# A change to a kernel

A Trainium2 kernel in Tile. Each change is traced through the code before it is run; then its result is given, and at the end why.

## The inputs

From the reference program:

~~~python
D_MODEL = 1024
BATCH = 1
SEQ = 512
DEPTH = 2
GRID_W = 64
CTX_LEN = 256
HEAD_DIM = 64
GROUP_W = D_MODEL // 4
N_HEADS = GROUP_W // HEAD_DIM
N_KV_HEADS = N_HEADS // 2
GQ = N_HEADS // N_KV_HEADS
KV_W = N_KV_HEADS * HEAD_DIM
IN_W = 5 * GROUP_W + 2 * (GROUP_W + 2 * KV_W)
SHORT_CONV = 3
CONF_CONV = 31
WINDOW = 128
Q_BLOCK = 128
N_EXPERTS = 16
EXPERT_FF = D_MODEL
CAPACITY_FACTOR = 2
ROPE_THETA = 10000.0
EPS = 1e-6
DEPTH_2 = 1
GDN_HEADS = 4
GDN_HEAD_DIM = 128
GDN_WIDTH = GDN_HEADS * GDN_HEAD_DIM
CONV_WIDTH = 4
CHUNK = 64
SWA_HEADS = 8
SWA_HEAD_DIM = 64
SWA_WIDTH = SWA_HEADS * SWA_HEAD_DIM
DILATED_CONFIGS = ((128, 1), (512, 4), (2048, 16))
BAND_BLOCK = 128
MIX_WIDTH = GDN_WIDTH + SWA_WIDTH
IN_SIZES = (3 * GDN_WIDTH, GDN_WIDTH, GDN_HEADS, GDN_HEADS, SWA_WIDTH, SWA_WIDTH, SWA_WIDTH)
IN_COLS = sum(IN_SIZES)
IN_SPLITS = tuple(int(c) for c in np.cumsum(IN_SIZES)[:-1])
D_FF = 2816
FFN_CONV_WIDTH = 3
RMS_EPS = 1e-6
L2_EPS = 1e-6
def setup_inputs(seed=0):
    out = dict(first_inputs(seed))
    for name, value in second_inputs(seed + 1).items():
        if name != "x":
            out[name + "_2"] = value
    return out
def setup_inputs(seed=0):
    import zlib
    import numpy as np
    out = dict(_drawn_inputs(seed))
    spreads = {}
    factors = {'ada_b': 2.932,
     'norm1_g': 6.313,
     'norm2_g': 6.537,
     'conv_b_b': 64.0,
     'conv_ln_g': 200.0,
     'conv_ln_b': 200.0,
     'sink': 8.0,
     'q_norm_g': 57.565,
     'k_norm_g': 179.969,
     'final_g': 4.461,
     'ln1_2': 3.564,
     'gdn_norm_2': 6.349,
     'ln2_2': 11.122,
     'ln_f_2': 21.485}
    for name, (base, spread) in spreads.items():
        noise = np.random.default_rng([zlib.crc32(name.encode()), seed]).standard_normal(out[name].shape)
        drawn = base * np.exp(spread * noise) if base else spread * noise
        out[name] = __import__('jax').numpy.asarray(drawn.astype(out[name].dtype))
    for name, factor in factors.items():
        out[name] = (out[name] * factor).astype(out[name].dtype)
    return out
~~~

## The kernel

This version passes the check below. Parts that the changes do not touch are left out, as marked.

~~~python
import math
from contextlib import ExitStack, nullcontext
import numpy as np
import concourse.bass as bass
import concourse.tile as tile
from concourse import mybir
F32 = mybir.dt.float32
F32R = mybir.dt.float32r
I32 = mybir.dt.int32
U32 = mybir.dt.uint32
AF = mybir.ActivationFunctionType
OP = mybir.AluOpType
# ... lines 13 to 18 left out
def _tables():
# ... lines 20 to 41 left out
    inv = (f(10000.0) ** (-np.arange(16, dtype=f) / f(16))).astype(f)
    ar = row[:, None] * inv
    ac = col[:, None] * inv
# ... lines 45 to 82 left out
def run_all(*gens):
    live = [[0.0, i, g, 1.0 / n] for i, (g, n) in enumerate(gens)]
    while live:
        x = min(live)
        try:
            next(x[2])
            x[0] += x[3]
        except StopIteration:
            live.remove(x)
def dense_part(g, n):
    for _ in range(n):
        next(g)
        yield
def steps(g, n):
    for _ in range(n):
        if next(g, g) is g:
            return
        yield
# ... lines 101 to 103 left out
def main_kernel(ctx, tc, I, out, stop=None, dbg=None, manual=False):
    nc = tc.nc
    V, A, T, G, SY = nc.vector, nc.scalar, nc.tensor, nc.gpsimd, nc.sync
    if manual:
        ctx.enter_context(tc.manual_schedule())
    def pool(es, name, bufs=1, side="left", space=None):
        kw = {} if space is None else dict(space=space)
        if space is None:
            kw["side"] = side
        return es.enter_context(tc.tile_pool(name=name, bufs=bufs, reuse_waits="tile", **kw))
    cst = pool(ctx, "cst")
    wp = pool(ctx, "wp", 5)
    raws = {}
# ... lines 117 to 122 stand in the diff
    stA = cst.tile([128, 768], F32)
    stB = []
    tab = cst.tile([128, 148], F32)
    cols = cst.tile([128, 4, 128], F32)
    M = [cst.tile([128, 48, 2], F32, name=f"mod{l}") for l in range(2)]
    s2 = cst.tile([128, 8, 32], F32)
    sinkb = cst.tile([128, 8], F32)
    nsink = cst.tile([128, 8], F32)
    ones = cst.tile([128, 128], F32)
    eps = cst.tile([128, 1], F32)
    nsc = cst.tile([128, 1], F32)
# ... lines 134 to 141 stand in the diff
                         .rearrange("(k p) c -> p k c", p=128))
            raws["ada", l, b, hf] = r
    tabL = []
    def tb(n):
        o, w = OFF1[n]
# ... lines 147 to 151 left out
    entry = ExitStack()
    ent = pool(entry, "ent", side="right")
# ... lines 154 to 169 left out
    ada_load(0, 0, ada0[:, 0])
    A.dma_start(xin, I["x"][0].rearrange("(t p) d -> p t d", p=128))
    ada_load(0, 1, ada0[:, 1])
    A.dma_start(cin, I["ctx"][0].rearrange("(t p) d -> p t d", p=128))
    ada_load(0, 2, ada0[:, 2])
    ada_load(0, 3, ada0[:, 3])
# ... lines 176 to 197 left out
    def sq_add(pl, dst, src, n, first, scale=1.0):
        if first:
            A.activation(dst, src, AF.Square, scale=scale)
        else:
            t = pl.tile([128, 512], F32, name="sq")
# ... lines 203 to 215 left out
                         start=(i == 0), stop=(i == len(accs) - 1))
        return st[:, 0:2 * nt:2]
    def bcast_cols(ps, r, t0, n):
        for t in range(n):
            T.transpose(ps[:, t * 128:(t + 1) * 128], r[:, t0 + t:t0 + t + 1].to_broadcast([128, 128]), ident)
# ... lines 221 to 228 stand in the diff
                for i in range(2):
# ... lines 230 to 235 stand in the diff
            p = psp.tile([128, 512], F32, name="misc")
            for j in range(4):
                T.transpose(p[:, 128 * j:128 * j + 128], sb[:, 128 * j:128 * j + 128], ident)
            mm = M[l][:, 4 * b:4 * b + 4, :]
            V.tensor_reduce(mm, p.rearrange("p (j q s) -> p j s q", j=4, q=4)[:, :, 0:2, :], axis=AX.X, op=OP.add)
            V.tensor_tensor(mm, mm, cols[:, g, o + 48 * l + 4 * b:o + 48 * l + 4 * b + 4, None].to_broadcast([128, 4, 2]),
                            op=OP.add)
            yield
    if True:
        with ExitStack() as e0:
            ep = pool(e0, "entp", 2, space=bass.MemoryType.PSUM)
            sqp = pool(e0, "sqe", 4)
            class PE_:
                def tile(self, shape, dt, name, bufs=None):
                    return ep.tile(shape, dt, name="tp", bufs=4)
# ... lines 251 to 258 left out
            ga = ada_gen(0, (0, 1, 2, 3), sqp, pse)
# ... lines 260 to 276 left out
            drain(ga)
        entry.close()
        def norm1(l, srcs, hh, hl, sqp, psp):
# ... lines 280 to 283 left out
            for s, (x, n) in enumerate(srcs):
                o = 512 * s
                with (tc.high_priority(offset=150) if l == 1 and s == 0 else nullcontext()):
# ... lines 287 to 289 left out
                    for k in range(8):
                        t1 = sqp.tile([128, 512], F32, name="sq")
                        V.scalar_tensor_tensor(t1[:, :n], x[:, k, :], a1[:, k, s:s + 1], rb[:, :n], op0=OP.mult, op1=OP.mult)
                        A.activation(hh[:, k, o:o + n], t1[:, :n], AF.Identity, bias=M[l][:, k, s:s + 1])
                        V.scalar_tensor_tensor(hl[:, k, o:o + n], t1[:, :n], M[l][:, k, s:s + 1],
                                               hh[:, k, o:o + n].bitcast(F32), op0=OP.add, op1=OP.subtract)
        def dense(units, hh, hl, dw, dps, la=3):
# ... lines 297 to 301 left out
            def split(i):
                if i < len(units):
                    nk = units[i][4] if len(units[i]) > 3 else 8
                    hi[i] = []
                    for a in range(0, nk, 4):
                        n = min(4, nk - a)
                        wh = dw.tile([128, 4, 128], F32R, name="wh")
                        wl = dw.tile([128, 4, 128], F32R, name="wl")
                        A.activation(wh[:, :n], raw[i][:, a:a + n], AF.Copy)
                        G.tensor_tensor(wl[:, :n], raw[i][:, a:a + n], wh[:, :n].bitcast(F32), op=OP.subtract)
                        hi[i].append((wh, wl))
# ... lines 313 to 316 left out
            for i, u in enumerate(units):
# ... lines 318 to 321 left out
                ws = hi.pop(i)
# ... lines 323 to 328 left out
                for k in range(nk):
                    wh, wl = ws[k // 4]
                    for w, h in ((wh, hh), (wh, hl), (wl, hh)):
# ... lines 332 to 336 left out
                    if k == 3:
                        yield
                yield
# ... lines 340 to 342 left out
                yield
        def colload(src, c0, n=128):
            def f(raw):
                SY.dma_start(raw[:, :, 0:n], src[:, c0:c0 + n].rearrange("(k p) c -> p k c", p=128))
            return f
        def colload2(src, ca, cb):
            def f(raw):
                for h, c in enumerate((ca, cb)):
# ... lines 351 to 357 stand in the diff
            for i, (s, n, mask) in enumerate(segs):
                if mask is not None:
                    ms = P[:, o:o + n]
                    V.tensor_tensor_reduce(out=ms, in0=s[:, :n], in1=mask, op0=OP.add, op1=OP.max,
                                           scale=1.0, scalar=NEG, accum_out=sm[:, i:i + 1])
                    ins.append(ms)
                else:
                    V.tensor_reduce(sm[:, i:i + 1], s[:, :n], axis=AX.X, op=OP.max)
                    ins.append(s[:, :n])
# ... lines 367 to 374 left out
            for i, (s, n, _) in enumerate(segs):
                A.activation(P[:, o:o + n], ins[i], AF.Exp, bias=nb, scale=scale, accum_out=sm[:, 4 + i:5 + i])
# ... lines 377 to 388 left out
            V.tensor_scalar(P[:, :o], P[:, :o], sm[:, 8:9], None, op0=OP.mult)
            return P, o
        def attend(ap, aps, groups, pw=768):
            items = []
            for gr in groups:
                st = {}
                for bi, n in enumerate(gr[1]):
                    items.append((gr, st, bi, n))
            Ps, PTs = {}, {}
            def scores(i, g):
                hd, n = items[i][0][0][g], items[i][3]
                segs = []
                for kT, w, mask in hd["segs"](n):
                    s = aps.tile([128, 512], F32, name="s")
                    T.matmul(s[:, :w], lhsT=hd["q"](n), rhs=kT, start=True, stop=True)
                    segs.append((s, w, mask))
                Ps[i, g] = softmax_rows(ap, segs, pw, hd["scale"](n), hd["nscale"](n), hd["sink"], hd["nsink"])
            def turn(i, g):
                P, w = Ps.pop((i, g))
                nt = w // 128
                PT = []
                for a in range(0, nt, 4):
                    e = min(nt, a + 4)
                    pt = aps.tile([128, 512], F32, name="pt")
                    for t in range(a, e):
                        T.transpose(pt[:, (t - a) * 128:(t - a + 1) * 128], P[:, t * 128:(t + 1) * 128], ident)
                    pb = ap.tile([128, 512], F32, name="PT", bufs=4)
# ... lines 416 to 419 left out
                    PT.append(pb)
# ... lines 421 to 435 left out
            for i in range(len(items) + 1):
                for g in range(2):
                    if i < len(items):
                        scores(i, g)
                        yield
                    if i > 0:
                        turn(i - 1, g)
                        yield
                if i > 0:
                    values(i - 1)
                    yield
        class Psum:
            def __init__(self, pl, bufs, alias={}):
                self.pl, self.bufs, self.alias = pl, bufs, alias
            def tile(self, shape, dt, name, bufs=None):
                name = self.alias.get(name, name)
                return self.pl.tile(shape, dt, name=name, bufs=self.bufs[name])
        def layer(l):
            has = l == 0
            NT = 768 if has else 512
            w_in = I["w_in"][l]
            srcs_kv = [(xT, 512), (xcT, 256)]
            with ExitStack() as es, ExitStack() as er:
                hlp = pool(es, "hlp")
                dw = pool(es, "dw", 3)
                sqp = pool(es, "sqp", 5)
                dp = pool(er, "dp", side="right")
                ap = pool(er, "ap", 2, side="right")
                ps = pool(es, "ps", space=bass.MemoryType.PSUM)
                psp = Psum(ps, {"px": 3, "s": 2, "pt": 1, "misc": 1, "y": 1}, {"pc": "px"})
                hh = hlp.tile([128, 8, 768], F32R)
                hl = hlp.tile([128, 8, 768], F32R)
                norm1(l, srcs_kv, hh, hl, sqp, psp)
                tabl = dp.tile([128, TAB1.shape[1] - 148], F32)
                G.dma_start(tabl, I["tab1"][:, 148:])
                tabL.append(tabl)
# ... lines 472 to 480 left out
                def rope(q, dst):
                    qs = sqp.tile([128, 512], F32, name="sq")
# ... lines 483 to 486 left out
                def ev_rope(dst):
                    def f(px, pc):
                        q = sqp.tile([128, 512], F32, name="sq")
# ... lines 490 to 494 left out
                def head_stats(px, pc, name):
                    nt = 6 if pc is not None else 4
                    sq = [sqp.tile([128, 512], F32, name="sq")]
                    A.activation(sq[0], px, AF.Square)
                    if pc is not None:
                        sq.append(sqp.tile([128, 512], F32, name="sq"))
                        A.activation(sq[1][:, :256], pc, AF.Square)
                    st = psp.tile([128, 512], F32, name="misc")
                    for t in range(nt):
                        T.matmul(st[:, 2 * t:2 * t + 2], lhsT=sq[t // 4][:, (t % 4) * 128:(t % 4 + 1) * 128], rhs=tb("hsel"),
# ... lines 505 to 508 left out
                def ev_dk(px, pc):
# ... lines 510 to 513 left out
                    for i, (p_, t0, n) in enumerate(((px, 0, 4), (pc, 4, 2))):
                        w = n * 128
                        k0 = sqp.tile([128, 512], F32, name="sq")
                        A.activation(k0[:, :w], p_, AF.Copy, scale=kn)
                        rx = sqp.tile([128, 512], F32, name="sq")
# ... lines 519 to 528 left out
                def ev_dq(j):
                    def f(px, pc):
# ... lines 531 to 536 left out
                        q = sqp.tile([128, 512], F32, name="sq")
# ... lines 538 to 542 left out
                def ev_v(dst):
                    def f(px, pc):
                        for p_, t0, n in ((px, 0, 4), (pc, 4, 2)):
                            vt = sqp.tile([128, 512], F32, name="sq")
# ... lines 547 to 555 left out
                ub = dp.tile([128, 2, PW + (PWC if has else 0)], F32)
# ... lines 557 to 569 left out
                def conv31():
                    acc = yT[:, 2:4, :]
                    cb = col("cb")
                    for j in range(2):
                        for o, n, b in ((0, 512, 0), (512, 256, PW))[:2 if has else 1]:
                            for t in range(31):
# ... lines 576 to 583 left out
                                if t % 4 == 3:
                                    yield
                            yield
                    for o, n in ((0, 512), (512, 256))[:2 if has else 1]:
# ... lines 588 to 593 left out
                        yield
                        sq = []
                        for j in range(2):
                            t = sqp.tile([128, 512], F32, name="sq")
                            A.activation(t[:, :n], acc[:, j, o:o + n], AF.Square)
                            sq.append(t)
                        st = psp.tile([128, 512], F32, name="misc")
                        nt = n // 128
                        for t in range(nt):
                            for j in range(2):
                                T.matmul(st[:, 2 * t:2 * t + 2], lhsT=sq[j][:, t * 128:(t + 1) * 128], rhs=ones[:, 0:2],
# ... lines 605 to 609 left out
                        yield
# ... lines 611 to 617 left out
                        yield
                acs = sgm
                uo = {0: 1, 1: 1 + 512 + 2}
                def mk_ua():
                    uab["t"] = dp.tile([128, 2, 514 + (258 if has else 0)], F32, name="ub")
# ... lines 623 to 630 left out
                def ev_ah(j):
                    def f(px, pc):
# ... lines 633 to 639 left out
                        for o, n, b in ((0, 512, 0), (512, 256, 514))[:2 if has else 1]:
# ... lines 641 to 661 left out
                u_kv = [unit("c_k", ev_rope(kTc), 768), unit("d_k", ev_dk, 768),
                        unit("c_v", ev_v(vC), 768), unit("d_v", ev_v(vD), 768)]
                u_q = [qunit("c_q", ev_rope(qC[:, j]), j) for j in range(2)] + \
                      [qunit("d_q", ev_dq(j), j) for j in range(2)]
                u_b = [unit("b_g", ev_bg(j), j=j) for j in range(2)] + [unit("b_v", ev_bv(j), j=j) for j in range(2)]
                u_a = [unit("a_c", ev_ac(j), j=j) for j in range(2)] + [unit("a_h", ev_ah(j), j=j) for j in range(2)] + \
# ... lines 668 to 670 left out
                def att_gen():
                    groups = []
                    for kv in range(2):
                        pr = slice(64 * kv, 64 * kv + 64)
                        hs = []
                        for g in range(2):
                            h = kv * 2 + g
                            def segs(n, pr=pr):
                                if n >= 4:
                                    return [(kTc[pr, 512:768], 256, None)]
                                a, b = max(0, n - 1), min(3, n + 1)
                                m0 = (a - n + 1) * 128
                                w = (b - a + 1) * 128
                                return [(kTc[pr, a * 128:(b + 1) * 128], w, tb("wmask")[:, m0:m0 + w]),
                                        (kTc[pr, 512:768], 256, None)]
                            def vs(n, pr=pr):
                                a, b = max(0, n - 1), min(3, n + 1)
                                ts = [4, 5] if n >= 4 else list(range(a, b + 1)) + [4, 5]
                                return [vC[:, t, pr] for t in ts]
                            hs.append(dict(q=q_of(qC, kv, g), segs=segs, v=vs, scale=lambda n: 0.125,
                                           nscale=lambda n: nsc[:, 0:1],
                                           sink=sinkb[:, 4 * l + h:4 * l + h + 1], nsink=nsink[:, 4 * l + h:4 * l + h + 1]))
                        groups.append((hs, tuple(range(4)), yT[:, 4 + kv, 0:512], 512))
                        if has:
                            groups.append((hs, (4, 5), yT[:, 4 + kv, 512:768], 256))
                        hs = []
                        for g in range(2):
                            def segs(n, pr=pr):
                                if n >= 4:
                                    return [(kTd[pr, 512:768], 256, None)]
                                return [(kTd[pr, 0:512], 512, None), (kTd[pr, 512:768], 256, None)]
                            def vs(n, pr=pr):
                                return [vD[:, t, pr] for t in ([4, 5] if n >= 4 else range(6))]
                            hs.append(dict(q=q_of(qD, kv, g), segs=segs, v=vs,
                                           scale=lambda n, kv=kv, g=g: rq[:, g, n, kv:kv + 1],
                                           nscale=lambda n, kv=kv, g=g: nrq[:, g, n, kv:kv + 1], sink=None, nsink=None))
                        groups.append((hs, tuple(range(4)), yT[:, 6 + kv, 0:512], 512))
                        if has:
                            groups.append((hs, (4, 5), yT[:, 6 + kv, 512:768], 256))
                    yield from attend(ap, psp, groups)
                def rest():
                    yield
                ga = iter(())
                if has:
                    def ada_rest():
# ... lines 716 to 730 stand in the diff
                        V.scalar_tensor_tensor(xT[:, m, :], px, M[l][:, 16 + m, 0:1], xT[:, m, :], op0=OP.mult, op1=OP.add)
                        sq_add(sqp, stA[:, 0:512], xT[:, m, :], 512, m == 0)
                        if pc is not None:
                            V.scalar_tensor_tensor(xcT[:, m, :], pc, M[l][:, 16 + m, 1:2], xcT[:, m, :],
                                                   op0=OP.mult, op1=OP.add)
                            sq_add(sqp, stA[:, 512:768], xcT[:, m, :], 256, m == 0)
                    return f
                drain(dense([(colload(I["w_out"][l], 128 * m), ev_o(m), NT) for m in range(8)], hh, hl, dw, psp))
                return rwp
        def experts(l, rwpA, nA, nB):
            has = l == 0
            NT = 768 if has else 512
            NTT = NT // 128
            srcs = [(xT, 512), (xcT, 256)][:2 if has else 1]
            seq = []
            for e in range(17):
                if e < 16:
                    seq.append(("g", e))
                if e > 0:
                    seq.append(("d", e - 1))
                if e < 16:
                    seq.append(("u", e))
# ... lines 753 to 758 left out
            def wload(n):
                for _ in range(n):
# ... lines 761 to 767 left out
                    elif k == "A":
                        r = rwpA.tile([128, 1024], F32, name="rawA", bufs=nA)
                    else:
                        r = rwpB[0].tile([128, 1024], F32, name="rawB", bufs=nB)
# ... lines 772 to 775 left out
            with ExitStack() as es:
# ... lines 777 to 785 left out
                with ExitStack() as e2:
# ... lines 787 to 799 left out
                    for s, (x, n) in enumerate(srcs):
# ... lines 801 to 803 left out
                        for k in range(8):
                            t1 = sqp.tile([128, 512], F32, name="sq")
# ... lines 806 to 828 left out
                    if has:
                        V.tensor_tensor(cmb[:, 0:2, 32:48], af[:, 4:6], sm[:, 4:6, None].to_broadcast([128, 2, 16]), op=OP.mult)
                    NP = 48 if has else 16
# ... lines 832 to 836 left out
                    for t in range(NTT):
                        ht = sqp.tile([128, 1024], F32, name="ht", bufs=2)
                        for hf in range(2):
                            p = psp.tile([128, 512], F32, name="misc")
                            for k in range(4):
                                T.transpose(p[:, k * 128:(k + 1) * 128], h2[:, hf * 4 + k, t * 128:(t + 1) * 128], ident)
                            A.activation(ht[:, hf * 512:(hf + 1) * 512], p, AF.Copy)
# ... lines 844 to 854 left out
                    if has:
                        V.memset(tg, 0.0)
                        V.memset(ti, 0.0)
                    for dst, src in ((tg, vals), (ti, idx)):
                        V.tensor_copy(dst[0:16].rearrange("p (r c) -> p r c", r=2), src[0:16, None, :].to_broadcast([16, 2, 64]))
                        if has:
# ... lines 861 to 867 left out
                    if has:
# ... lines 869 to 873 left out
                for hf in range(2):
                    V.tensor_copy(tA[0:64, hf, :], tok[0:64, hf:16:2])
                    V.tensor_copy(tA[64:128, hf, :], tok[64:128, 1 - hf:16:2])
                if has:
# ... lines 878 to 882 left out
                NX = 96 if has else 64
# ... lines 884 to 896 left out
                def xpose(e):
                    if e >= 16:
                        return
                    x = xg.pop(e)
                    xt = sp.tile([128, 8, NX], F32, name="xt")
                    for hf in range(2):
                        p = ps.tile([128, 512], F32, name="tr", bufs=2)
                        for k in range(4):
                            T.transpose(p[:, k * NX:(k + 1) * NX], x[:, (hf * 4 + k) * 128:(hf * 4 + k + 1) * 128],
                                        ident[:NX, :NX])
                        A.activation(xt[:, hf * 4:hf * 4 + 4, :].rearrange("p k c -> p (k c)"), p[:, :4 * NX], AF.Copy)
                    xsT[e] = xt
                def prod(px, pc, e, u, w, lx, lc, first, last):
                    for g in range(2):
                        hf = g ^ (e % 2)
                        T.matmul(px[64 * g:64 * g + 64, :], lhsT=lx(u), rhs=w[:, 512 * hf:512 * hf + 512],
                                 start=first, stop=last)
                    if has:
# ... lines 915 to 920 left out
                Y = {}
                def run_gu(w, e, mid):
                    px = ps.tile([128, 512], F32, name=("ax" if w == "g" else "ux"))
                    pc = ps.tile([128, 256], F32, name=("ac" if w == "g" else "uc")) if has else None
                    xt = xsT[e]
                    for u in range(8):
                        r = wt.pop((w, e, u))
# ... lines 928 to 933 left out
                def act(e):
                    ax, ac = acc.pop(("g", e))
                    sa = sp.tile([128, NX * 8], F32, name="sa")
                    A.activation(sa[:, 0:512], ax, AF.Silu)
                    if has:
                        A.activation(sa[:, 512:768], ac, AF.Silu)
                    acc["s", e] = sa
                def mul(e):
                    ux, uc = acc.pop(("u", e))
                    sa = acc["s", e]
                    V.tensor_tensor(sa[:, 0:512], ux, sa[:, 0:512], op=OP.mult)
                    if has:
                        V.tensor_tensor(sa[:, 512:768], uc, sa[:, 512:768], op=OP.mult)
                def hpose(e):
                    sa = acc.pop(("s", e))
                    h = sp.tile([128, NX // 16, 128], F32, name="hT")
                    p = ps.tile([128, 512], F32, name="tr", bufs=2)
# ... lines 951 to 953 left out
                    if has:
                        p = ps.tile([128, 512], F32, name="tr", bufs=2)
# ... lines 956 to 959 left out
                def down(e):
                    px = ps.tile([128, 512], F32, name="yx")
                    pc = ps.tile([128, 256], F32, name="yc") if has else None
                    h = hT.pop(e)
                    def lx(kt):
                        hf, j = divmod(kt, 4)
                        g = hf ^ (e % 2)
# ... lines 967 to 971 left out
                    for u in range(8):
                        r = wt.pop(("d", e, u))
                        prod(px, pc, e, u, r, lx, lc, u == 0, u == 7)
                        wload(1)
                    if e % 4 == 0:
                        Y["x", 0] = sp.tile([128, 2, 2, 512], F32R, name="Yx", bufs=2)
                        Y["x", 1] = sp.tile([128, 2, 2, 512], F32R, name="Yx", bufs=2)
                        if has:
                            Y["c"] = sp.tile([128, 2, 4, 256], F32R, name="Yc", bufs=1)
                    y = Y["x", (e % 4) // 2]
                    for g in range(2):
                        hf = g ^ (e % 2)
                        pr = slice(64 * g, 64 * g + 64)
                        gc = gcol[pr, e:e + 1]
                        A.activation(y[pr, 0, hf, :], px[pr, :], AF.Copy, scale=gc)
                        V.scalar_tensor_tensor(y[pr, 1, hf, :], px[pr, :], gc, y[pr, 0, hf, :].bitcast(F32),
                                               op0=OP.mult, op1=OP.subtract)
                    if has:
                        y = Y["c"]
                        for g in range(4):
                            q = (g - e) % 4
                            pr = slice(32 * g, 32 * g + 32)
# ... lines 994 to 997 left out
                def onehots(qd, pr):
                    ohs = []
                    for hf in range(2):
                        oh = sp.tile([128, 512], F32R, name="oh", bufs=4)
                        V.tensor_scalar(oh, iota, tA[:, hf, 2 * qd + pr:2 * qd + pr + 1], None, op0=OP.is_equal)
                        ohs.append(oh)
                    return ohs
                def scatter_x(qd, prs, last=False):
                    ohs = {pr: onehots(qd, pr) for pr in prs}
                    for m in range(8):
                        hf, c = divmod(m, 4)
                        p = ps.tile([128, 512], F32, name="tr", bufs=2)
                        n = 0
                        for pr in prs:
                            for hl_ in range(2):
                                T.matmul(p, lhsT=Y["x", pr][:, hl_, hf, c * 128:(c + 1) * 128], rhs=ohs[pr][hf],
# ... lines 1014 to 1016 left out
                        if last:
                            sq_add(sp, stA[:, 0:512], xT[:, m, :], 512, m == 0)
                            if not has:
                                sq_add(sp, stB[0], xT[:, m, :], 512, m == 0, scale=col("fg")[:, m:m + 1])
                def scatter_c(qd, last=False):
                    for q in range(4):
                        oh = sp.tile([128, 256], F32R, name="ohc", bufs=2)
                        V.tensor_scalar(oh, iota[:, :256], tC[:, q, qd:qd + 1], None, op0=OP.is_equal)
                        for c in range(2):
                            m = 2 * q + c
                            p = ps.tile([128, 512], F32, name="tr", bufs=2)
                            for hl_ in range(2):
                                T.matmul(p[:, :256], lhsT=Y["c"][:, hl_, q, c * 128:(c + 1) * 128], rhs=oh,
# ... lines 1030 to 1034 left out
                def scatter(qd):
                    scatter_x(qd, (0, 1))
                    if has:
# ... lines 1038 to 1041 left out
                for e in range(17):
# ... lines 1043 to 1049 left out
                    if e < 16:
                        mid = [lambda: xpose(e + 1)]
                        if e > 0 and e % 4 == 0:
                            mid.append(lambda: scatter(e // 4 - 1))
                        run_gu("u", e, mid)
                        mul(e)
                        gather(e + 2)
                    if e == 14:
                        scatter_x(3, (0,))
                scatter_x(3, (1,), last=True)
# ... lines 1060 to 1066 stand in the diff
                e1 = es.enter_context(ExitStack())
                sqp = pool(e1, "sqp3", W2)
                ps = pool(es, "ps2", 1, space=bass.MemoryType.PSUM)
                psp = Psum(ps, {"px": 2, "s": 1, "pt": 1, "g": 2, "misc": 1, "y": 1})
                psg = Psum(ps, {"g": 2}, {"misc": "g"})
                hh = f2.tile([128, 8, 512], F32R)
                hl = f2.tile([128, 8, 512], F32R)
                r1 = roots(sqp, tok_sums(psp, [stA], 4), 4, 1.0 / 1024)
                q1 = sqp.tile([128, 8], F32, name="q1", bufs=2)
# ... lines 1076 to 1081 stand in the diff
                bcast_cols(rb2, r2, 0, 4)
                def to_parts(t1, k):
                    A.activation(hh[:, k, :], t1, AF.Copy)
                    V.tensor_tensor(hl[:, k, :], t1, hh[:, k, :].bitcast(F32), op=OP.subtract)
                for k in range(8):
                    V.scalar_tensor_tensor(xT[:, k, :], xT[:, k, :], col("fg")[:, k:k + 1], rb1, op0=OP.mult, op1=OP.mult)
                    t1 = sqp.tile([128, 512], F32, name="sq")
# ... lines 1089 to 1091 left out
                with e1:
# ... lines 1093 to 1111 left out
                    for k in range(8):
                        for w, h in ((wbh, hh), (wbh, hl), (wbl, hh)):
                            T.matmul(pb[0:8, :], lhsT=w[:, k, :], rhs=h[:, k, :], start=(n == 0), stop=(n == 23))
                            n += 1
                    baT = sqp.tile([8, 512], F32, name="sq")
# ... lines 1117 to 1158 left out
                    def conv4(px, j):
                        t = sqp.tile([128, 512], F32, name="sq")
# ... lines 1161 to 1165 left out
                    def ev_qk(j):
                        def f(px, pc):
# ... lines 1168 to 1170 left out
                            sq = sqp.tile([128, 512], F32, name="sq")
                            V.tensor_tensor(sq, dst, dst, op=OP.mult)
                            st = psp.tile([128, 512], F32, name="misc")
                            for t_ in range(4):
                                T.matmul(st[:, 2 * t_:2 * t_ + 2], lhsT=sq[:, t_ * 128:(t_ + 1) * 128], rhs=ones[:, 0:2],
# ... lines 1176 to 1195 left out
                        return (colload(w_in, c0), ev, 512)
                    drain(dense([u(512 + 128 * j, ev_qk(4 + j)) for j in range(4)] +
                                [u(128 * j, ev_qk(j)) for j in range(4)] +
                                [u(1024 + 128 * j, ev_vv(8 + j)) for j in range(4)], hh, hl, dw, psp))
                    def hb(m):
# ... lines 1201 to 1215 stand in the diff
                            A.activation(d, d, AF.Exp)
                            D.append(d)
                        pk = psg.tile([128, 512], F32, name="misc")
                        pq = psg.tile([128, 512], F32, name="misc")
                        for h in range(4):
                            T.matmul(pk[:, h * 128:(h + 1) * 128], lhsT=qk[:, 4 + h, cs], rhs=qk[:, 4 + h, cs], start=True, stop=True)
                            T.matmul(pq[:, h * 128:(h + 1) * 128], lhsT=qk[:, 4 + h, cs], rhs=qk[:, h, cs], start=True, stop=True)
                        AT = sqp.tile([128, 4, 128], F32, name="AT", bufs=2)
                        V.tensor_tensor(flat(AT), pk, flat(D[0]), op=OP.mult)
                        Aq = sqp.tile([128, 4, 128], F32, name="Aq", bufs=2)
# ... lines 1226 to 1245 stand in the diff
                                T.matmul(p[:, h * 128:(h + 1) * 128], lhsT=P1[:, h, :], rhs=Y[:, h, :], start=True, stop=True)
                            if lv < 6:
                                p2 = psg.tile([128, 512], F32, name="misc")
                                for h in range(4):
# ... lines 1250 to 1255 stand in the diff
                                T.matmul(p[:, h * 128:(h + 1) * 128], lhsT=qk[:, 4 + h, cs], rhs=S[:, h, :], start=True, stop=True)
                            for h in range(4):
                                V.scalar_tensor_tensor(Vb[:, c, h, :], p[:, h * 128:(h + 1) * 128], nbe[:, c, h:h + 1],
                                                       Vb[:, c, h, :], op0=OP.mult, op1=OP.add)
# ... lines 1260 to 1268 stand in the diff
                                T.matmul(p[:, h * 128:(h + 1) * 128], lhsT=qk[:, h, cs], rhs=S[:, h, :], start=True, stop=True)
                            for h in range(4):
                                A.activation(o[:, h, :], p[:, h * 128:(h + 1) * 128], AF.Copy, scale=eG[:, c, h:h + 1])
                        if c < 3:
# ... lines 1273 to 1279 stand in the diff
                            for h in range(4):
                                T.matmul(p[:, h * 128:(h + 1) * 128], lhsT=Kd[:, h, :], rhs=vn[:, h, :], start=True, stop=True)
                            Sn = sqp.tile([128, 4, 128], F32, name="S", bufs=2)
                            if S is None:
                                V.tensor_copy(flat(Sn), p)
                            else:
                                for h in range(4):
                                    V.scalar_tensor_tensor(Sn[:, h, :], S[:, h, :], eGL[:, c, h:h + 1],
                                                           p[:, h * 128:(h + 1) * 128], op0=OP.mult, op1=OP.add)
                        p = psg.tile([128, 512], F32, name="misc")
                        for h in range(4):
                            T.matmul(p[:, h * 128:(h + 1) * 128], lhsT=Aq[:, h, :], rhs=vn[:, h, :], start=True, stop=True)
                        if S is not None:
                            V.tensor_tensor(flat(o), flat(o), p, op=OP.add)
# ... lines 1294 to 1301 stand in the diff
                        r = roots(sqp, so[:, :4], 4, 1.0 / 128)
                        V.tensor_tensor(o, o, r[:, :4, None].to_broadcast([128, 4, 128]), op=OP.mult)
                        p = psg.tile([128, 512], F32, name="misc")
# ... lines 1305 to 1310 stand in the diff
                            A.activation(t, px, AF.Silu)
                            V.tensor_tensor(yT[:, h, :], yT[:, h, :], t, op=OP.mult)
                        return f
                    def ev_cp(dst):
                        def f(px, pc):
                            A.activation(dst, px, AF.Copy)
                        return f
                    def ev_vb(vb):
                        def f(px, pc):
                            vt = sqp.tile([128, 512], F32, name="sq")
                            A.activation(vt, px, AF.Copy)
                            p = psp.tile([128, 512], F32, name="misc")
                            for t in range(4):
                                T.transpose(p[:, t * 128:(t + 1) * 128], vt[:, t * 128:(t + 1) * 128], ident)
                            V.tensor_copy(vb, p.rearrange("p (t c) -> p t c", t=4))
                        return f
                    def att(j, qb, kb, vb):
# ... lines 1328 to 1334 stand in the diff
                                q=lambda n, pr=pr: qb[pr, n * 128:(n + 1) * 128],
                                segs=lambda n, pr=pr, th=th: [(kb[pr, 0:(n + 1) * 128], (n + 1) * 128, th[:, 384 - 128 * n:512])],
                                v=lambda n, pr=pr: [vb[:, t, pr] for t in range(n + 1)],
                                scale=lambda n: 0.125, nscale=lambda n: nsc[:, 0:1], sink=None, nsink=None))
                        yield from attend(ap, psp, [(hs, tuple(range(4)), yT[:, 4 + j, :], 512)], 512)
                    for j in range(4):
# ... lines 1341 to 1343 left out
                        drain(dense([u(2056 + 128 * j, ev_cp(qb)), u(2568 + 128 * j, ev_cp(kb)),
                                     u(3080 + 128 * j, ev_vb(vb))], hh, hl, dw, psp))
                        drain(att(j, qb, kb, vb))
                    drain(dense([u(1536 + 128 * h, ev_z(h)) for h in range(4)], hh, hl, dw, psp))
# ... lines 1348 to 1354 left out
                    drain(dense([(colload(I["w_out_2"][0], 128 * m), ev_o2(m), 512) for m in range(8)], hh, hl, dw, psp))
                if stop == "s":
                    return
                with ExitStack() as e1:
# ... lines 1359 to 1363 left out
                    for k in range(8):
                        t1 = sqp.tile([128, 512], F32, name="sq")
# ... lines 1366 to 1371 left out
                    def ev_g(j):
                        def f(px, pc):
                            t = sqp.tile([128, 512], F32, name="sq")
# ... lines 1375 to 1381 left out
                    def ev_u(j):
                        def f(px, pc):
                            t = sgs.pop(j)
# ... lines 1385 to 1389 left out
                    for j in range(22):
                        us.append((colload(I["w_gate_2"][0], 128 * j), ev_g(j), 512))
                        us.append((colload(I["w_up_2"][0], 128 * j), ev_u(j), 512))
                    drain(dense(us, hh, hl, dw, psp))
# ... lines 1394 to 1399 left out
                    for m in range(8):
                        us.append((dload(m, 0, 8), None, 512, 0, 8))
                        us.append((dload(m, 8, 8), None, 512, 8, 8))
                        us.append((dload(m, 16, 6), ev_o2(m), 512, 16, 6))
                    drain(dense(us, fh, fl, dw, psp))
                if stop == "f":
                    return
                with ExitStack() as e1:
# ... lines 1408 to 1412 left out
                    for t in range(4):
                        ot = op_.tile([128, 1024], F32, name="ot")
                        for hf in range(2):
                            p = psp.tile([128, 512], F32, name="misc")
                            for k in range(4):
                                T.transpose(p[:, k * 128:(k + 1) * 128], xT[:, hf * 4 + k, t * 128:(t + 1) * 128], ident)
                            A.activation(ot[:, hf * 512:(hf + 1) * 512], p, AF.Copy, scale=r[:, t:t + 1])
                        SY.dma_start(out[0, t * 128:(t + 1) * 128, :], ot)
        def dump():
            SY.dma_start(dbg["xT"], xT)
            if stop in ("l0", "e0"):
# ... lines 1424 to 1431 stand in the diff
                experts(l, rwp, *((18, 2), (20, 6))[l])
            if stop == f"e{l}":
                return dump()
        second()
        if stop:
            return dump()
_INS = ['x', 'c', 'ctx', 'c_ctx', 'ada_w', 'ada_b', 'norm1_g', 'norm2_g', 'w_in', 'conv_a_w', 'conv_b_w', 'conv_b_b',
# ... lines 1439 to 1441 left out
def kernel(**inputs):
# ... lines 1443 to 1445 left out
    arrays, I = {}, {}
# ... lines 1447 to 1450 left out
        I[name] = nc.dram_tensor(f"in_{name}_dram", a.shape, mybir.dt.from_np(a.dtype), kind="ExternalInput").ap()
    out = nc.dram_tensor("out_0_dram", (1, 512, 1024), F32, kind="ExternalOutput").ap()
    with tile.TileContext(nc) as tc, ExitStack() as ctx:
        main_kernel(ctx, tc, I, out)
    r = _run(nc, [arrays], core_ids=[0])
    return r.results[0]["out_0_dram"]
~~~

## The check

Each version is built for the chip and then run in the instruction-level simulator with its race detector on. The run must end, and the outputs must be finite and agree with the reference within bounds. A version can fail by a data race, a semaphore race, a deadlock, NaN or inf, wrong values, a read of memory that it has not written, or a refusal by the build. The simulator fills memory that was never written with NaN and refuses most reads of bytes that still belong to an earlier tile. Tile gives a tile its slot at its first write; tiles of one tag take their slots in the order in which the code first writes them, while other ready work may be reordered; a deadlock over slots is found when the kernel is built.

## Change 1, to the kernel above

~~~diff
--- before.py
+++ after.py
@@ -117,6 +117,8 @@
     RO = {}
     lc = ExitStack()
     ctx.enter_context(lc)
+    sb_es = ExitStack()
+    ctx.enter_context(sb_es)
     lctx = pool(lc, "lctx", side="right")
     xT = cst.tile([128, 8, 512], F32)
     xcT = lctx.tile([128, 8, 256], F32)
@@ -134,8 +136,10 @@
     def raw_tile():
         raw = wp.tile([128, 1024], F32, name="raw")
         return raw
-    def ada_load(l, b, tile_=None):
-        for hf in range(4):
+    def ada_load(l, b, tile_=None, hfs=range(4)):
+        for hf in hfs:
+            if ("ada", l, b, hf) in raws:
+                continue
             r = raw_tile() if tile_ is None else tile_[:, hf, :]
             SY.dma_start(r.rearrange("p (k c) -> p k c", k=2),
                          I["ada_w"][l, hf * 256:(hf + 1) * 256, b * 512:(b + 1) * 512]
@@ -221,8 +225,7 @@
     def ada_gen(l, blocks, pl, psp):
         g, o, n = RO["adab"]
         for b in blocks:
-            if ("ada", l, b, 0) not in raws:
-                ada_load(l, b)
+            ada_load(l, b)
             p = psp.tile([128, 512], F32, name="misc")
             for hf in range(4):
                 r = raws.pop(("ada", l, b, hf)).rearrange("p (k c) -> p k c", k=2)
@@ -230,6 +233,8 @@
                     q = (hf % 2) * 2 + i
                     T.matmul(p[32 * q:32 * q + 32, :], lhsT=s2[:, hf * 2 + i, :], rhs=r[:, i, :],
                              start=(hf < 2), stop=(hf >= 2))
+            if 3 < b < 11:
+                ada_load(l, b + 1, hfs=range(3))
             sb = pl.tile([128, 512], F32, name="sq")
             A.activation(sb, p, AF.Copy)
             yield
@@ -351,7 +356,7 @@
                     SY.dma_start(raw[:, :, 64 * h:64 * h + 64], src[:, c:c + 64].rearrange("(k p) c -> p k c", p=128))
             return f
         def softmax_rows(ap, segs, pw, scale, nscale, sink, nsk):
-            P = ap.tile([128, pw], F32, name="P", bufs=3)
+            P = ap.tile([128, pw], F32, name="P", bufs=3 if pw > 512 else 2)
             o = 0
             sm = ap.tile([128, 16], F32, name="sms", bufs=6)
             ins = []
@@ -716,15 +721,17 @@
                         yield from ada_gen(0, range(4, 12), sqp, psp)
                         yield from ada_gen(1, range(0, 12), sqp, psp)
                     ga = ada_rest()
-                gd = dense((u_kv + u_q if has else u_q + u_kv) + u_b + u_a, hh, hl, dw, psp)
-                run_all((dense_part(gd, 12 * 3), 36), (steps(ga, 24), 24))
-                run_all((gd, 18), (att_gen(), 120 if has else 80), (conv31(), 42 if has else 21), (ga, 20))
+                gd = dense(u_b + (u_kv + u_q if has else u_q + u_kv) + u_a, hh, hl, dw, psp)
+                run_all((dense_part(gd, 4 * 3), 12), (steps(ga, 8), 8))
+                run_all((dense_part(gd, 8 * 3), 24), (steps(ga, 16), 16), (conv31(), 42 if has else 21))
+                run_all((gd, 18), (att_gen(), 120 if has else 80), (ga, 20))
                 for k in (4, 5, 6, 7, 2, 3, 0, 1):
                     A.activation(hh[:, k, :NT], yT[:, k, :], AF.Copy)
                     V.tensor_tensor(hl[:, k, :NT], yT[:, k, :], hh[:, k, :NT].bitcast(F32), op=OP.subtract)
                 er.close()
                 if not has:
                     lc.close()
+                    stB.append(pool(sb_es, "stb", side="right").tile([128, 512], F32, name="stB"))
                 rwp = rwp_es.enter_context(tc.tile_pool(name=f"rwp{l}", bufs=1, reuse_waits="tile", side="right"))
                 def ev_o(m):
                     def f(px, pc):
@@ -1060,7 +1067,7 @@
                 if has:
                     scatter_c(3, last=True)
         def second():
-            W2 = 6
+            W2 = 3
             with ExitStack() as es:
                 f2 = pool(es, "f2", 1)
                 dw = pool(es, "dw2", 3)
@@ -1076,6 +1083,7 @@
                 V.tensor_tensor(q1[:, :4], r1[:, :4], r1[:, :4], op=OP.mult)
                 V.tensor_tensor(q1[:, :4], tok_sums(psp, stB, 4), q1[:, :4], op=OP.mult)
                 r2 = roots(sqp, q1[:, :4], 4, 1.0 / 1024)
+                sb_es.close()
                 rb1 = psp.tile([128, 512], F32, name="misc")
                 bcast_cols(rb1, r1, 0, 4)
                 rb2 = psp.tile([128, 512], F32, name="misc")
@@ -1201,15 +1209,17 @@
                         return t2(m)[:, None, :].to_broadcast([128, 4, 128])
                     def flat(x):
                         return x.rearrange("p h c -> p (h c)")
-                    S = None
-                    for c in range(4):
+                    inv = {}
+                    S_ = [None]
+                    NGQ = 4
+                    def prep(c):
                         cs = slice(c * 128, (c + 1) * 128)
                         D = []
                         for gcol_, m in ((Gp, "nstrict"), (Gc, "ncaus")):
                             pr = psg.tile([128, 512], F32, name="misc")
                             for h in range(4):
                                 T.transpose(pr[:, h * 128:(h + 1) * 128], gcol_[:, c, h:h + 1].to_broadcast([128, 128]), ident)
-                            d = sqp.tile([128, 4, 128], F32, name="sq")
+                            d = sqp.tile([128, 4, 128], F32, name="gq", bufs=NGQ)
                             for h in range(4):
                                 V.scalar_tensor_tensor(d[:, h, :], pr[:, h * 128:(h + 1) * 128], nG[:, c, h:h + 1], t2(m),
                                                        op0=OP.add, op1=OP.add)
@@ -1226,20 +1236,21 @@
                         V.tensor_tensor(flat(Aq), pq, flat(D[1]), op=OP.mult)
                         X = sqp.tile([128, 4, 128], F32, name="X", bufs=2)
                         Y = sqp.tile([128, 4, 128], F32, name="Y", bufs=2)
-                        Q = sqp.tile([128, 4, 128], F32, name="sq")
+                        Q = sqp.tile([128, 4, 128], F32, name="gq", bufs=NGQ)
                         G.tensor_tensor(Q, AT, hb("lev0"), op=OP.mult)
                         V.tensor_tensor(Y, ident[:, None, :].to_broadcast([128, 4, 128]), Q, op=OP.subtract)
                         p = psg.tile([128, 512], F32, name="misc")
                         for h in range(4):
                             T.transpose(p[:, h * 128:(h + 1) * 128], Y[:, h, :], ident)
                         A.activation(flat(X), p, AF.Copy)
+                        yield
                         for lv in range(1, 7):
-                            Q = sqp.tile([128, 4, 128], F32, name="sq")
+                            Q = sqp.tile([128, 4, 128], F32, name="gq", bufs=NGQ)
                             G.tensor_tensor(Q, AT, hb(f"lev{lv}"), op=OP.mult)
                             p = psg.tile([128, 512], F32, name="misc")
                             for h in range(4):
                                 T.matmul(p[:, h * 128:(h + 1) * 128], lhsT=Q[:, h, :], rhs=X[:, h, :], start=True, stop=True)
-                            P1 = sqp.tile([128, 4, 128], F32, name="sq")
+                            P1 = sqp.tile([128, 4, 128], F32, name="gq", bufs=NGQ)
                             A.activation(flat(P1), p, AF.Copy)
                             p = psg.tile([128, 512], F32, name="misc")
                             for h in range(4):
@@ -1250,6 +1261,12 @@
                                     T.matmul(p2[:, h * 128:(h + 1) * 128], lhsT=Y[:, h, :], rhs=P1[:, h, :], start=True, stop=True)
                                 V.tensor_tensor(flat(X), flat(X), p2, op=OP.subtract)
                             V.tensor_tensor(flat(Y), flat(Y), p, op=OP.subtract)
+                            yield
+                        inv[c] = (Aq, Y)
+                    def state(c):
+                        cs = slice(c * 128, (c + 1) * 128)
+                        Aq, Y = inv.pop(c)
+                        S = S_[0]
                         if S is not None:
                             p = psg.tile([128, 512], F32, name="misc")
                             for h in range(4):
@@ -1260,9 +1277,9 @@
                         p = psg.tile([128, 512], F32, name="misc")
                         for h in range(4):
                             T.matmul(p[:, h * 128:(h + 1) * 128], lhsT=Y[:, h, :], rhs=Vb[:, c, h, :], start=True, stop=True)
-                        vn = sqp.tile([128, 4, 128], F32, name="sq")
+                        vn = sqp.tile([128, 4, 128], F32, name="gs", bufs=3)
                         A.activation(flat(vn), p, AF.Copy)
-                        o = sqp.tile([128, 4, 128], F32, name="sq")
+                        o = sqp.tile([128, 4, 128], F32, name="gs", bufs=3)
                         if S is not None:
                             p = psg.tile([128, 512], F32, name="misc")
                             for h in range(4):
@@ -1273,7 +1290,7 @@
                             p = psg.tile([128, 512], F32, name="misc")
                             for h in range(4):
                                 T.transpose(p[:, h * 128:(h + 1) * 128], qk[:, 4 + h, cs], ident)
-                            Kd = sqp.tile([128, 4, 128], F32, name="sq")
+                            Kd = sqp.tile([128, 4, 128], F32, name="gs", bufs=3)
                             for h in range(4):
                                 A.activation(Kd[:, h, :], p[:, h * 128:(h + 1) * 128], AF.Copy, scale=ekd[:, c, h:h + 1])
                             p = psg.tile([128, 512], F32, name="misc")
@@ -1294,8 +1311,8 @@
                         else:
                             V.tensor_copy(flat(o), p)
                         if c < 3:
-                            S = Sn
-                        sq = sqp.tile([128, 4, 128], F32, name="sq")
+                            S_[0] = Sn
+                        sq = sqp.tile([128, 4, 128], F32, name="gs", bufs=3)
                         V.tensor_tensor(sq, o, o, op=OP.mult)
                         so = sqp.tile([128, 8], F32, name="so", bufs=4)
                         V.tensor_reduce(so[:, :4], sq, axis=AX.X, op=OP.add)
@@ -1305,6 +1322,12 @@
                         for h in range(4):
                             T.transpose(p[:, h * 128:(h + 1) * 128], o[:, h, :], ident)
                         A.activation(yT[:, 0:4, cs], p.rearrange("p (h c) -> p h c", h=4), AF.Copy, scale=col("gdn"))
+                    run_all((prep(0), 7), (prep(1), 7))
+                    state(0)
+                    state(1)
+                    run_all((prep(2), 7), (prep(3), 7))
+                    state(2)
+                    state(3)
                     def ev_z(h):
                         def f(px, pc):
                             t = sqp.tile([128, 512], F32, name="sq")
@@ -1328,7 +1351,7 @@
                         hs = []
                         for g_ in range(2):
                             h = 2 * j + g_
-                            th = sqp.tile([128, 512], F32, name="th", bufs=3)
+                            th = sqp.tile([128, 512], F32, name="th", bufs=2)
                             V.scalar_tensor_tensor(th, t2("dtab"), -(2.0 ** -(h + 1)), t2("ltab"), op0=OP.mult, op1=OP.add)
                             pr = slice(64 * g_, 64 * g_ + 64)
                             hs.append(dict(
@@ -1424,8 +1447,6 @@
                 SY.dma_start(dbg["xcT"], xcT)
         for l in range(2):
             with ExitStack() as rwp_es:
-                if l == 1:
-                    stB.append(pool(ctx, "stb").tile([128, 512], F32, name="stB"))
                 rwp = layer(l)
                 if stop == f"l{l}":
                     return dump()
~~~

### Trace

1. Hunks in order.
 - `sb_es` is entered on `ctx` after `lc`.
 - `ada_load` gains `hfs` and skips keys already in `raws`; `ada_gen` always calls it and, for `3 < b < 11`, prefetches three tiles of block b+1 (tag "raw", pool `wp`, 5 slots).
 - `P` has 2 slots when `pw` is 512.
 - Dense unit order becomes u_b, q/kv, u_a; conv31 moves to the second of three phases.
 - `stB` moves to a right-side pool opened after `lc.close()`, and is closed in `second`.
 - `W2` goes from 6 to 3.
 - The chunk loop is split into `prep` and `state` with tags "gq" (4) and "gs" (3).
 - `th` goes from 3 to 2.

2. `sb_es` and the pool stack. On the right side the layer-1 order is: `er.close()` (dp, ap gone), `lc.close()` (lctx gone), "stb" opened, then "rwp1" on top. `rwp_es` ends with the loop body, so rwp1 is popped before `second()`. Does `second` open a right-side pool above stb before `sb_es.close()`? The printed ones, f2, dw2, sqp3 and ps2, are left-side or PSUM. The pop is in order, and closing again at the exit of `ctx` is empty.

3. Who writes `stB[0]` and who reads it? `sq_add(sp, stB[0], xT[:, m, :], 512, m == 0, ...)` under `not has`: at m=0 the activation writes all 512 columns, and m=1..7 add. Its printed reader, `tok_sums(psp, stB, 4)`, stands two lines before `sb_es.close()`. The append precedes experts(1). Its bytes may be lctx's old ones, but the pool close makes Tile order them by the releases.

4. Ada keys. Entry blocks 0..3 have all four keys from `ada0`, so `continue` is taken four times; b=3 fails `3 < b`. Layer 0, b=4: no key, four loads, four pops, then (0,5,0..2) is loaded. b=5: three skipped, hf 3 loaded, all four popped. b=10 prefetches 11; b=11 prefetches nothing. For l=1, b=0..4 load in full, 5..11 as above. The generator is drained in the third `run_all`, so no key is left holding a slot.

5. Can three held "raw" slots starve dense? First writes go hf0-2(b), dense load k, hf3(b). While the three are held, dense has at most two slots, so load k waits for the split of k-2 and for the matmuls of block b-1, not for more. That split depends on earlier units, and the earlier units' tiles come before ada block b's PSUM tile in "misc". So load k does not wait on block b.

6. Then hf3(b) needs all but one of the live dense tiles split. Formerly the order was load k, hf0, hf1, hf2, hf3: with five slots, hf3 also had to find three ada tiles and at most one dense tile. The number demanded is thus the same, and the first matmul could take "misc" at hf0 in both forms. The wait set of hf3 has not grown. The bodies of load and lookahead in `dense` are left out.

7. Phase counts. Each printed unit yields three times: `k == 3`, after the matmuls, and at the end. Four u_b units make 12, eight q/kv make 24, and the remaining 18 make six u_a units; 54 in all, as 36+18 before. Ada takes 8+16 = 24 steps, then the rest. For l=1, `next(g, g) is g` ends `steps` at once.

8. Are producers before consumers? conv31 reads `ub`, written by the u_b evacuations, all of which end in phase 1. att_gen reads q, k and v, complete after phase 2. `mk_ua` takes a second tile named "ub" in `dp` (one slot), which must wait for conv31's reads: conv31 is now drained in code before u_a's phase. `acs = sgm` is also reused only by u_a, after u_b. So those overlaps are looser than before.

9. conv31 beside the q/kv evacuations shares "sq" (5) and the single "misc" bank. The printed `sq` pair is allocated and reduced between yields; ada's `sb` lives across one yield. Evacuations need sq slots before their own misc tile, and each tile's readers depend only on earlier misc tiles. Some conv31 lines (588 to 593, 605 to 617) are left out. Nothing printed closes a cycle.

10. `P` with two slots. At item i, P(i,0) follows P(i-1,0) and P(i-1,1), both live, and `turn(i-1, 0)` comes later in code. Does the turn depend on P(i,0)? It needs P(i-1,0), one "pt" bank (w ≤ 512 gives one pt) freed by the previous turn's copy, and a PT slot freed by earlier values. The score matmul ahead on TensorE writes "s", not P, so it can finish; the "s" bank is freed by the softmax of (i-1,1). The transposes release P(i-1,0), then the VectorE reduce writes P(i,0). P(i,1) likewise waits on turn(i-1,1), whose pt slot comes from turn(i-1,0). No cycle.

11. `th`: two tiles per `att(j)`, drained before the next j; two slots hold both.

12. `prep`. First trip: D[0], D[1] take gq slots 1 and 2, Q the third; D's readers (`AT`, `Aq`) come before Q. No gq tile lives across a yield; a level uses Q and P1. prep(0) and prep(1) together keep AT, Aq, X, Y twice, equal to `bufs=2`. In the "g" banks (2), `p` and `p2` are live together, both consumed before the yield. At lv=6 there is no p2. `inv[c]` is set after lv 6; `run_all` exhausts both before `state(0)`. prep(2) takes Aq and Y slots that state(0) released.

13. `state`. gs at c=0: vn, Kd, then o (first written by the copy), then sq: vn's last read (`rhs=vn`, the Aq product) precedes sq. At c=1: vn, o, Kd, sq; three live, and sq follows vn's release. "S" with two slots: Sn(2) needs S(0), read last in state(1). `S = S_[0]` is the only local assignment, so no unbound name.

14. Operands: GpSimd still reads AT and tables in SBUF only, and the Trainium skill's GPSIMD reference forbids it only PSUM. No matmul flags or widths change except the issue order; each [128,128] product has start and stop, so nothing accumulates across a shared bank.

15. `W2 = 3`: printed users hold one or two "sq" tiles (`conv4`'s t, `sq`; `vt`; `baT`). The `roots` body and lines 1117 to 1158 are left out. Space inside sqp3: −6 KiB for sq, +14 for gq and gs, −2 for th; P saves 2 and stb is freed. The growth is small and the total cannot be formed.

16. Weighing. The riskiest new access is the prefetched raw tiles held across dense loads; it is closed by the unchanged demand of hf3 and by the skip `in raws`. Next is P with two slots, closed by the turn not needing the newer P. Space and the unseen "sq" users leave a remainder of doubt. The forecast is a pass.

Verdict before the run: it passes the check (chance of passing: 79 in 100).

### Result

The version passed the check.

## Why change 1 passed

A near version deadlocked:

~~~text
DeadlockException: Deadlock detected!
Tile Y_15232 (needed by I-15235, InstTensorTensor from kernel.py::1241) is waiting for a slot of tag 'Y' (without tag= or offset=, a tile's tag is its name) of pool 'sqp3' (bufs=2); all of that tag's slots are held by Y_14852, Y_15185.
Tile Aq_15229 (needed by I-15230, InstTensorTensor from kernel.py::1236) is waiting for a slot of tag 'Aq' (without tag= or offset=, a tile's tag is its name) of pool 'sqp3' (bufs=2); all of that tag's slots are held by Aq_14849, Aq_15182.
[cut]
~~~

From that version to this one:

~~~diff
--- before.py
+++ after.py
@@ -1325,7 +1325,8 @@
                     run_all((prep(0), 7), (prep(1), 7))
                     state(0)
+                    state(1)
                     run_all((prep(2), 7), (prep(3), 7))
-                    for c in range(1, 4):
-                        state(c)
+                    state(2)
+                    state(3)
                     def ev_z(h):
                         def f(px, pc):
~~~

The tightest place is the pair of tags "Aq" and "Y", each with `bufs=2`. `inv[c] = (Aq, Y)` keeps both tiles past the end of `prep(c)`, until `state(c)` has read them. `run_all((prep(0), 7), (prep(1), 7))` therefore fills both slots of each tag. `prep(2)` and `prep(3)` need two more, and the lines `state(0)` and `state(1)` before the second `run_all` supply the last reads that free them.

The near version left `state(1)` in a loop after the second `run_all`. `state(0)` freed one slot per tag, and `prep(2)` took it. `prep(3)` then waited for a slot held by chunk 1, while `state(1)` stood behind that prep in code order. Standing behind is not enough by itself, since other ready work may be reordered; but both write `psg` tiles of the one tag "g", so by the code-order rule the first `psg` tile of `state(1)` could not be written before those of `prep(3)`, most of which need the Y that was waiting.

The message fits: Y_15232 and Aq_15229 wait, with Y_14852, Y_15185 and Aq_14849, Aq_15182 as holders. It names no chunk. From the spacing of the numbers, the holders are likely chunks 1 and 2 and the waiters chunk 3.

The deciding rule comes from the check's text and the message: a tag has `bufs` slots, and its tiles are first written in code order. The near version failed while being built, so nothing reached a chip. Behaviour of the passing version on a chip: not run.

The trace in hindsight. Step 12 decided it: two Aq and two Y slots, with "prep(2) takes Aq and Y slots that state(0) released". It stops short of the deciding half, that `prep(3)` needs the slots which `state(1)` releases, and step 16 ranks the raw tiles and P as riskiest instead. Recounted: 12 + 24 + 18 = 54 dense yields; two live gs tiles at c=0 and three at c=1; −6, +14 and −2 KiB in sqp3. Steps 5, 6, 8, 9 and 15 rested partly on left-out lines (the loading in `dense`, parts of conv31, `mk_ua`, other "sq" users). The pass settles the doubts about space and slot deadlock for this build.

To carry over. When a loop is split into interleaved producers and later consumers, count for each tag the tiles carried from one to the other, and check that the consumer of every carried tile stands in the code before the first write that needs its slot, or at least does not wait on that write by data or by the first-write order of a tag, for the last producer of a batch as well as the first.
